# A change to a kernel

A Trainium2 kernel in raw Bass. Each change is traced through the code before it is run; then its result is given, and at the end why.

## The inputs

From the reference program:

~~~python
D_MODEL = 1024
BATCH = 1
SEQ = 512
DEPTH = 1
CHUNK = 64
POOL_WIDTH = 1024
POOL_WINDOWS = (2, 4, 8, 16)
POOL_GROUPS = len(POOL_WINDOWS)
POOL_GROUP_WIDTH = POOL_WIDTH // POOL_GROUPS
HGRN_WIDTH = 1024
HGRN_EXPAND = 128
HGRN_HEADS = HGRN_WIDTH // HGRN_EXPAND
HGRN_HEAD_V = HGRN_WIDTH // HGRN_HEADS
MIX_WIDTH = POOL_WIDTH + HGRN_WIDTH
IN_WIDTH = 2 * POOL_WIDTH + 4 * HGRN_WIDTH
EPS = 1e-6
GRID_W = 64
CTX_LEN = 256
D_MIX = D_MODEL
C_CONV = D_MIX // 2
CONV_K = 31
N_HEADS = 8
QK_NOPE = 64
QK_ROPE = 32
V_DIM = 64
Q_LORA = 384
KV_LORA = 256
D_FF = 2816
FFN_K = 3
Q_BLOCK = 128
ROPE_THETA = 10000.0
LN_EPS = 1e-5
ALPHA = (2 * DEPTH) ** 0.25
BETA = (8 * DEPTH) ** -0.25
D_IN = 2 * C_CONV + Q_LORA + KV_LORA + QK_ROPE
SOFTMAX_SCALE = (QK_NOPE + QK_ROPE) ** -0.5
_drawn_inputs = setup_inputs
def setup_inputs(seed=0):
    out = dict(first_inputs(seed))
    for name, value in second_inputs(seed + 1).items():
        if name != "x":
            out[name + "_2"] = value
    return out
def setup_inputs(seed=0):
    import zlib
    import numpy as np
    out = dict(_drawn_inputs(seed))
    spreads = {}
    factors = {'ada_b': 4.357,
     'pool_scale': 5.366,
     'hgrn_norm_w': 4.186,
     'norm_post_w': 3.524,
     'ctx_2': 7.958,
     'b_ada_2': 3.485,
     'conv_dw_b_2': 8.0,
     'conv_ln_g_2': 7.4,
     'conv_ln_b_2': 40.026,
     'q_norm_g_2': 8.0,
     'kv_norm_g_2': 8.0,
     'b_o_2': 5.389,
     'ln1_b_2': 2.683,
     'ffn_dw_b_2': 8.0,
     'b_down_2': 5.698,
     'ln2_b_2': 2.823}
    for name, (base, spread) in spreads.items():
        noise = np.random.default_rng([zlib.crc32(name.encode()), seed]).standard_normal(out[name].shape)
        drawn = base * np.exp(spread * noise) if base else spread * noise
        out[name] = __import__('jax').numpy.asarray(drawn.astype(out[name].dtype))
    for name, factor in factors.items():
        out[name] = (out[name] * factor).astype(out[name].dtype)
    return out
~~~

## The kernel

This version passes the check below. Parts that the changes do not touch are left out, as marked.

~~~python
import numpy as np
from contextlib import ExitStack
import concourse.bass as bass
from concourse import mybir
F32 = mybir.dt.float32
F32R = mybir.dt.float32r
U8 = mybir.dt.uint8
ALU = mybir.AluOpType
ACTF = mybir.ActivationFunctionType
AX = mybir.AxisListType
MUL, ADD, SUB = ALU.mult, ALU.add, ALU.subtract
S = 512
# ... lines 13 to 25 left out
def stream_layout():
# ... lines 27 to 59 left out
    def rows(name, *tiles):
        w(*[(name, 0, r0, 2, [(c, 512)]) for r0, c in tiles])
# ... lines 62 to 94 left out
    tiles = [(2 * q, c) for c in (0, 512) for q in range(11)]
    for n in range(0, 22, 2):
        rows("w_down_2", *tiles[n:n + 2])
# ... lines 98 to 178 left out
class Banks:
# ... lines 180 to 184 left out
    def take(self, name, at=None):
        i = self.n % len(self.bufs) if at is None else at
        self.n = i + 1
        self.was[name], self.held[i], self.no[name] = self.held[i], name, i
        return self.bufs[i]
# ... lines 190 to 208 left out
NRAW, NW = 3, 4
# ... lines 210 to 276 left out
def build_in(nc, ctx, A, out, consts, masks):
# ... lines 278 to 443 left out
    def halves_of(l, *tiles):
        return [z.rearrange("p (n b) -> p n b", b=1 << l) for z in tiles]
# ... lines 446 to 569 left out
        for nb in range(4, 32):
# ... lines 571 to 637 left out
    def act_prog(e):
        a = Eng(e)
        def split(nb):
            if nb >= len(BLOCKS):
                return
            n, at, size = BLOCKS[nb]
            a.wait_ge(raw_sem(n), n)
            if nb >= NW:
                a.wait_ge(S_.p_blk, nb - NW)
            lo_ = 512 if nb < NW else 0
            a.copy(WH[nb % NW][:, lo_:size], raw_of(n)[:, at + lo_:at + size]).then_inc(S_.a_w, nb)
# ... lines 649 to 676 left out
            elif step == 16:
                a.wait_ge(S_.g_s, ("pow", h))
                a.wait_ge(S_.v_h, ("h", 3))
                for j in range(4):
                    op = a.act(XT[:, h, js(j)], aux.of(("o", h))[:, js(j)], ACTF.Identity, scale=sct(h % 2)[:, 4 + j:5 + j])
                op.then_inc(S_.a_ax, ("o", h))
        def recur(nb):
            for t in range(4):
                for h, step in heads_at(nb, t):
                    hgrn(h, step)
        def gates(h):
            Vb, Kb, Bb, Qb, Gb = head_bufs(h)
            a.act(Kb, main.of(("z", h, 1)), ACTF.Sigmoid).then_inc(S_.a_ev, ("z", h, 1))
            a.wait_ge(S_.v_s, "lb")
            a.wait_ge(S_.a_ev, ("z", h, 1))
            a.act(Bb, Kb, ACTF.Identity, bias=LB[:, h:h + 1], scale=OML[:, h:h + 1])
            a.act(Kb, Kb, ACTF.Identity, bias=OML[:, h:h + 1], scale=LT[:, h:h + 1]).then_inc(S_.a_s, ("k", h))
        def head(h, b):
            Vb, Kb, Bb, Qb, Gb = head_bufs(h)
            z = main.of(("z", h, b))
            a.wait_ge(S_.p_blk, 4 * h + b)
            if h > 1:
                a.wait_ge(S_.p_sm, ("qs", h - 2))
            if b == 0:
                a.copy(Vb, z).then_inc(S_.a_ev, ("z", h, b))
            elif b == 1:
                gates(h)
            elif b == 2:
                a.copy(Qb, z).then_inc(S_.a_ev, ("z", h, b))
            else:
                if h > 1:
                    a.wait_ge(S_.v_ax, ("dg", h - 2))
                a.act(Gb, z, ACTF.Silu).then_inc(S_.a_ev, ("z", h, b))
        a.dma(CR2[0:1, :], A["rows"][0:1, 0:D]).then_inc(S_.c, "c", by=16)
        a.dma(PC[:, :], A["params"][:, :]).then_inc(S_.par, "par", by=16)
        a.dma(IDN[:, :], consts[:, 0:128]).then_inc(S_.idn, "idn", by=16)
        a.wait_ge(S_.g_s, "npow")
        a.act(NM[:, 9:10], NPOW[:, 0:1], ACTF.Silu)
        def x_squares(i):
            a.wait_ge(S_.x[i // 2], "x")
            a.act(NORM2[i // 2], XLT[:, i, :], ACTF.Square, scale=2.0 ** -5, acc=sct(0)[:, i:i + 1]).then_inc(S_.a_s, ("xsq", i))
        x_squares(0)
        for c in range(2):
            a.wait_ge(S_.p_sm, ("c", c))
            op = a.act(ROW["c"][:, 512 * c:512 * c + 512], main.of(("z", 0, 2 + c)), ACTF.Silu)
        op.then_inc(S_.a_s, "c")
        x_squares(2)
        a.wait_ge(S_.v_s, "lt")
        a.act(LT, LT, ACTF.Exp).then_inc(S_.a_s, "lt")
        for i in range(4):
            a.wait_ge(S_.g_s, "xd")
            a.wait_ge(S_.v_s, ("xsq", 3))
            a.act(XLT[:, i, :], XLT[:, i, :], ACTF.Identity, scale=sct(0)[:, 4 + i:5 + i]).then_inc(S_.a_s, ("xs", i))
        def modulated(k):
            a.wait_ge(S_.p_sm, ("xh", k))
            a.wait_ge(S_.v_s, ("a1", k))
            a.act(U[k], aux.of(("xh", k)), ACTF.Identity, bias=M1[:, k:k + 1], scale=A1[:, k:k + 1]).then_inc(S_.a_ax, ("xh", k))
        def h_high(k):
            a.wait_ge(S_.a_ax, ("xh", k))
            a.copy(HH[:, k, :], U[k]).then_inc(S_.a_h, ("h", k))
        modulated(0)
        modulated(1)
        split(0)
        split(1)
        h_high(0)
        h_high(1)
        split(2)
        split(3)
        modulated(2)
        h_high(2)
        a.act(NM[:, 10:11], NPOW[:, 0:1], ACTF.Sigmoid)
        modulated(3)
        h_high(3)
        modulated(4)
        h_high(4)
        modulated(5)
        h_high(5)
        a.dma(MK[:, :], masks[:, :]).then_inc(S_.msk, by=16)
        a.dma(FAC[:, :], consts[:, 640:704]).then_inc(S_.msk, "m", by=16)
        modulated(6)
        h_high(6)
        modulated(7)
        h_high(7)
# ... lines 760 to 767 stand in the diff
        a.copy(head_bufs(0)[4], main.of(("z", 0, 3))).then_inc(S_.a_ev, ("z", 0, 3))
        split(NW + 1)
        split(NW + 2)
        split(NW + 3)
        for step in range(-8, 0):
            hgrn(0, step)
        for h in range(1, 8):
            for b in range(4):
                recur(4 * h + b)
                if h == 1 and b == 0:
                    a.wait_ge(S_.a_ev, ("z", 0, 3))
                    a.act(head_bufs(0)[4], head_bufs(0)[4], ACTF.Silu).then_inc(S_.a_s, "g0")
                    split(4 + NW)
                    split(5 + NW)
                    a.wait_ge(S_.crow, "cr")
                    a.act(ROW["cc"], ROW["cc"], ACTF.Silu)
                    a.act(ROW["c2"], ROW["c2"], ACTF.Silu).then_inc(S_.a_s, "c2")
                    a.wait_ge(S_.p_blk, 4)
                else:
                    if b == 0:
                        head(h - 1, 3)
                    if 4 * h + b == 5:
                        a.wait_ge(S_.p_blk, 5)
                    else:
                        after(4 * h + b)
                if b < 3:
                    head(h, b)
        def mix(kk, src, name, gate=None):
            a.wait_ge(*name)
            if gate:
                a.wait_ge(*gate)
            a.copy(mix_at(kk)[0], src).then_inc(S_.a_h, ("mix", kk))
        def tail(p, m):
            a.wait_ge(S_.v_s, ("pd", p, m))
            if p < 3:
                a.wait_ge(S_.p_blk, {2: 40, 1: 46, 0: 52}[p])
            src = UP[1 + p % 2]
            a.copy(DH[:, m, :], src[:, 16:]).then_inc(S_.a_h, ("d", p, m))
        def pool_gate(p, m, nb):
            after(nb)
            if p == 3:
                a.wait_ge(S_.p_sm, ("qs", 6))
            elif p < 2:
                a.wait_ge(S_.v_h, ("mix", 2 * (p + 2) + 1))
            a.act(GPS[p % 2][:, m, :], main.of(("gp", p, m)), ACTF.Silu).then_inc(S_.a_ev, ("gp", p, m))
        def pool_u(p, m, nb):
            after(nb)
            if m or p < 3:
                was = (p, 0) if m else (p + 1, 1)
                a.wait_ge(S_.v_s, ("pd",) + was)
            else:
                a.wait_ge(S_.p_sm, ("kt", 7))
            a.copy(UP[0][:, 16:], main.of(("u", p, m))).then_inc(S_.a_ev, ("u", p, m))
        def pool_mix(p, m, nb):
            kk = 2 * p + m
            mix(kk, GPS[p % 2][:, m, :], (S_.v_ev if p else S_.v_ax, ("pm", p, m)), None if kk >= 2 else (S_.p_blk, 53))
            split(nb + NW)
        for h in range(2):
            mix(8 + h, XT[:, h, :], (S_.v_ax, ("dg", h)))
        for m in range(2):
            recur(32 + m)
            if m == 0:
                head(7, 3)
            pool_gate(3, m, 32 + m)
        for m in range(2):
            recur(34 + m)
            if m:
                tail(3, 0)
            pool_u(3, m, 34 + m)
        for p, nb in ((2, 36), (1, 42), (0, 48)):
            recur(nb)
            pool_gate(p, 0, nb)
            tail(p + 1, 1)
            recur(nb + 1)
            pool_gate(p, 1, nb + 1)
            pool_u(p, 0, nb + 2)
            for m in range(2):
                pool_mix(p + 1, m, nb + 3 + m)
            tail(p, 0)
            pool_u(p, 1, nb + 5)
# ... lines 848 to 881 left out
        for nb in range(B_OUT, B_OUT + 14):
# ... lines 883 to 1168 left out
        for nb in range(B_O + 1, B_O + 4):
# ... lines 1170 to 1208 left out
        for nb in range(B_DOWN, len(BLOCKS) - NW):
# ... lines 1210 to 1214 left out
            r_square("f", i, 1)
        for c in range(2):
            cs = slice(512 + 256 * c, 768 + 256 * c)
            a.wait_ge(S_.v_st, ("f", "r3", c))
            a.wait_ge(S_.a_st)
            a.act(YG[3][:, 0:256], XLT[:, 3, cs], ACTF.Square, scale=2.0 ** -5, acc=LAST[:, 4 + c:5 + c]).then_inc(S_.a_st, ("f", "q3", c))
    def dve_prog(e):
        v = Eng(e)
        def split(nb):
            if nb >= len(BLOCKS):
                return
            n, at, size = BLOCKS[nb]
            v.wait_ge(S_.a_w, nb)
            i, lo_ = nb % NW, 512 if nb < NW else 0
            v.tt(WL[i][:, lo_:size], raw_of(n)[:, at + lo_:at + size], WH[i][:, lo_:size].bitcast(F32), SUB).then_inc(S_.v_w, nb)
        def after(nb):
            split(nb + NW)
            v.wait_ge(S_.p_blk, nb)
        def dot(n, i, vec):
            _, name, j0, step = LAY[n]
            j = j0 + i * step
            w = raw_of(n)[:, D * i:D * i + D]
            dst, bias = (M1, "ada_b") if name == "ada_w" else (MC if vec == "cc" else M2, "b_ada_2")
            v.wait_ge(raw_sem(n), n)
            v.wait_ge(S_.a_s, "c" if vec == "c" else "c2")
            if vec == "cc":
                v.wait_ge(S_.v_ada)
            last = (i, vec) == dots_of(n)[-1]
            v.put(lambda e: e.tensor_tensor_reduce(
                out=PROD if vec == "cc" else w, in0=w, in1=ROW[vec], scale=1.0, scalar=col(bias, j), op0=MUL, op1=ADD,
                accum_out=dst[:, j:j + 1])).then_inc(S_.v_ada, (name, j, vec), *[("item", n)] * last)
        def dots(nb, t):
            for what in DOTS.get((nb, t), ()):
                dot(*what)
        def diag(dst, cols, n, name):
            for j in range(n):
                op = v.ts(dst[:, js(j)], IDN[:, :], cols[:, j:j + 1], None, MUL)
            op.then_inc(S_.v_s, ("diag", name))
        def lo(dst, src, hi, ready, name):
            v.wait_ge(S_.a_h, ready)
            v.tt(dst, src, hi.bitcast(F32), SUB).then_inc(S_.v_h, name)
        def x_squares(i):
            v.wait_ge(S_.x[i // 2], "x")
            v.dot(NORM2[2], XLT[:, i, :], XLT[:, i, :], MUL, sct(0)[:, i:i + 1], scale=1.0 / D).then_inc(S_.v_s, ("xsq", i))
        x_squares(1)
        v.wait_ge(S_.par, "par")
        hlb = col("hgrn_lower_bounds", 0, 8)
        v.tt(LT, hlb, hlb, SUB).then_inc(S_.v_s, "lt")
        v.wait_ge(S_.v_s, ("xsq", 1))
        x_squares(3)
        v.wait_ge(S_.a_s, ("xsq", 2))
        v.wait_ge(S_.v_s, ("xsq", 3))
        v.ts(sct(0)[:, 8:12], sct(0)[:, 0:4], EPS1, None, ADD).then_inc(S_.v_s, "xv")
        def first_dots(k):
            for i, vec in dots_of(FIRST_ADA[k]):
                dot(FIRST_ADA[k], i, vec)
            v.wait_ge(S_.v_ada, ("ada_w", k, "c"))
            v.stt(A1[:, k:k + 1], M1[:, 8 + k:9 + k], 1.0, col("norm_pre_w", k), ADD, MUL).then_inc(S_.v_s, ("a1", k))
        def h_low_first(*ks):
            for k in ks:
                lo(HL[:, k, :], U[k], HH[:, k, :], ("h", k), ("h", k))
        first_dots(0)
        first_dots(1)
        v.wait_ge(S_.a_s, "lt")
        v.recip(OML, LT).then_inc(S_.v_s)
        v.wait_ge(S_.v_s)
        v.tt(LT, LT, OML, MUL).then_inc(S_.v_s)
        v.wait_ge(S_.v_s)
        v.tt(LB, LT, LT, SUB).then_inc(S_.v_s)
        v.wait_ge(S_.v_s)
        v.ts(LT, LB, 1.0, None, SUB)
        v.ts(OML, LB, -1.0, 1.0, MUL, ADD).then_inc(S_.v_s, "lb")
        split(0)
        split(1)
        first_dots(2)
        split(2)
        split(3)
        for k in (3, 4, 5):
            first_dots(k)
        h_low_first(4)
# ... lines 1295 to 1301 stand in the diff
            def up(l):
                half, blk = 1 << (l - 2), 1 << (l - 1)
                Kv, Qv = halves_of(l - 1, Kb, Qm)
                f = pairs_of(h, l - 1)
                n = 512 // blk
                if l == 2:
                    v.wait_ge(S_.p_sm, ("sc", h, 0))
                else:
                    v.wait_ge(S_.g_s, ("tot", h, l - 1))
                    v.wait_ge(S_.v_s, ("uq", h, l - 1))
                v.wait_ge(S_.a_s, ("xk", h, l - 1))
                v.tt(Kv[:, :, 0:half], Kv[:, :, 0:half], f[:, :, 1:2].broadcast_to([128, n, half]), MUL).then_inc(S_.v_s, ("uk", h, l))
                v.wait_ge(S_.a_s, ("xq", h, l - 1))
                v.tt(Qv[:, :, half:blk], Qv[:, :, half:blk], f[:, :, 0:1].broadcast_to([128, n, half]), MUL)\
                    .then_inc(S_.v_s, ("uq", h, l))
            def sc(l):
                half, blk = (0, 128) if l == 0 else (1 << (l - 1), 1 << l)
                o = AT[:, :].rearrange("p (j n b) -> p j n b", n=128 // blk, b=blk)[:, :, :, half:blk]
                at = 256 * (1 - l % 2)
                bk = aux.of(("sc", h, PIECE[l]))
                d = (bk if l == 0 else bk[:, at:at + 256]).rearrange("p (j n b) -> p j n b", j=4, b=blk - half)
                m = MKv[:, l, :].rearrange("p (j n b) -> p j n b", j=1, b=blk)[:, :, :, half:blk]\
                    .broadcast_to([128, 4, 128 // blk, blk - half])
                v.wait_ge(S_.p_sm, ("sc", h, PIECE[l]))
                if l == 0:
                    v.wait_ge(S_.g_s, ("at0", h))
                    v.wait_ge(S_.msk, "m")
                else:
                    v.wait_ge(S_.v_ax, ("in", h, l - 1))
                v.where(o, m, d).then_inc(S_.v_ax, ("in", h, l), *[("sc", h, PIECE[l])] * (l % 2 == 0))
            if step == -3:
                v.wait_ge(S_.a_s, ("k", h))
                v.wait_ge(S_.a_ev, ("z", h, 2))
                if h == 0:
                    v.wait_ge(S_.v_h, ("h", 3))
                if h > 1:
                    v.wait_ge(S_.p_sm, ("qs", h - 2))
                v.tt(Qm, Qb, Bb, MUL).then_inc(S_.v_s, ("uq", h, 1))
            if -2 <= step < 4:
                up(step + 4)
            if step == 3:
                up(8)
            if step == -1:
                sc(0)
            elif step == 6:
                for l in range(1, 7):
                    sc(l)
                v.wait_ge(S_.p_sm, ("sc", h, 4))
                v.wait_ge(S_.v_ax, ("in", h, 6))
                for odd in range(2):
                    op = v.cp(AT[0:64, :].rearrange("p (j n) -> p j n", n=128)[:, odd:4:2, 64:128],
                              main.of(("s7", h))[64 * odd:64 * odd + 64, 0:128].rearrange("p (j n) -> p j n", n=64))
                op.then_inc(S_.v_ev, ("s7", h))
            elif step == 10:
                v.wait_ge(S_.p_sm, ("kv", h))
                if h:
                    v.wait_ge(S_.p_sm, ("qs", h - 1))
                for c in range(3):
                    kv = aux.of(("kv", h))[:, js(c)]
                    if c == 0:
                        op = v.cp(SS[:, 0, :], kv)
                    else:
                        v.wait_ge(S_.v_s)
                        op = v.stt(SS[:, c, :], SS[:, c - 1, :], totals(h, 8)[:, c:c + 1], kv, MUL, ADD)
                    op.then_inc(S_.v_s, *[("ss", h), ("kv", h)] * (c == 2))
            elif step == 15:
                v.wait_ge(S_.a_s, ("osq", h))
                v.ts(sct(h % 2)[:, 0:4], sct(h % 2)[:, 8:12], 1.0 / 128, EPS1, MUL, ADD).then_inc(S_.v_s, ("st", h))
            elif step == 19:
                v.wait_ge(S_.p_sm, ("dg", h))
                v.wait_ge(*((S_.a_ev, ("z", h, 3)) if h else (S_.a_s, "g0")))
# ... lines 1373 to 1379 stand in the diff
        for n in (1, 2, 3):
            split(NW + n)
        for step in range(-8, 0):
            hgrn(0, step)
        for h in range(1, 8):
            for b in range(4):
                nb = 4 * h + b
                for t in range(4):
                    for h2, step in heads_at(nb, t):
                        hgrn(h2, step)
                    dots(nb, t)
                after(nb)
        def mix_low(kk, src):
            lo(mix_at(kk)[1], src, mix_at(kk)[0], ("mix", kk), ("mix", kk))
        def tail(p, m):
            src, wd = UP[1 + p % 2], 2 << p
            v.wait_ge(S_.g_s, ("us", p, m))
            v.tt(src[:, 16:16 + wd], src[:, 16:16 + wd], FAC[:, 16 * p:16 * p + wd], MUL).then_inc(S_.v_s)
            v.wait_ge(S_.v_s)
            v.stt(src[:, 16:], src[:, 16:], 1.0 / wd, UP[0][:, 16:], MUL, SUB).then_inc(S_.v_s, ("pd", p, m))
            lo(DL[:, m, :], src[:, 16:], DH[:, m, :], ("d", p, m), ("d", p, m))
        def pool_mix(p, m, nb):
            v.wait_ge(S_.p_blk, nb)
            kk = 2 * p + m
            x = GPS[p % 2][:, m, :]
            v.wait_ge(S_.a_ev, ("gp", p, m))
            bks, sem = (main, S_.v_ev) if p else (aux, S_.v_ax)
            v.stt(x, bks.of(("pm", p, m)), col("pool_scale", kk), x, MUL, MUL).then_inc(sem, ("pm", p, m))
            mix_low(kk, x)
            split(nb + NW)
        def with_dots(nb):
            for t in range(4):
                for h, step in heads_at(nb, t) if nb < B_OUT else ():
                    hgrn(h, step)
                dots(nb, t)
        v.wait_ge(S_.v_ada, ("ada_w", 23, "c"))
        v.tt(G1, M1[:, 16:24], col("norm_post_w", 0, 8), MUL).then_inc(S_.v_s, "g1")
        for h in range(2):
            mix_low(8 + h, XT[:, h, :])
        for nb in range(32, 36):
            with_dots(nb)
            if nb == 35:
                tail(3, 0)
            split(nb + NW)
        for p, nb in ((2, 36), (1, 42), (0, 48)):
            with_dots(nb)
            split(nb + NW)
            tail(p + 1, 1)
            with_dots(nb + 1)
            split(nb + 1 + NW)
            with_dots(nb + 2)
            split(nb + 2 + NW)
            for m in range(2):
                pool_mix(p + 1, m, nb + 3 + m)
            with_dots(nb + 5)
            tail(p, 0)
            split(nb + 5 + NW)
        for h in range(2, 8):
            mix_low(8 + h, XT[:, h, :])
        def tile_done(name, i, h, first, second):
            if h and i < 3:
                v.wait_ge(S_.p_sm, (name, i))
            else:
                v.wait_ge(S_.p_blk, second if h else first)
        def gated(i, h):
            hs, col_ = slice(512 * h, 512 * h + 512), slice(4 * h + i, 4 * h + i + 1)
            tile_done("y", i, h, B_OUT + 9, B_OUT + 17)
            if i == 0 and h == 0:
                v.wait_ge(S_.row, "g1")
                v.wait_ge(S_.p_sm, ("qs", 7))
                v.wait_ge(S_.v_s, ("ss", 7))
                v.wait_ge(S_.v_h, ("mix", 15))
                for n in range(2):
                    v.wait_ge(S_.x[2 + n], "x2")
            v.dot(XLT[:, i, hs], y_bank(i, h), G1R[h], MUL, FGY[:, col_]).then_inc(S_.v_st, ("gy", i, h))
            v.wait_ge(S_.v_st, ("gy", i, h))
            v.dot(E0[:, :], XLT[:, i, hs], XT2[:, i, hs], MUL, FXG[:, col_], scale=1.0 / D).then_inc(S_.v_st, ("xg", i, h))
        for nb in range(B_OUT, B_OUT + 14):
            if nb in (B_OUT + 4, B_OUT + 5):
                pool_mix(0, nb - B_OUT - 4, nb)
# ... lines 1460 to 1781 left out
        for nb in range(B_O + 1, B_O + 4):
# ... lines 1783 to 1865 left out
        for nb in range(B_DOWN, len(BLOCKS) - NW):
# ... lines 1867 to 1889 left out
    def pe_prog(e):
        pe = Eng(e)
        def take(name, at=None):
            bk = main.take(name, at)
            if main.before(name) is not None:
                pe.wait_ge(EV, main.before(name))
            return bk
        def take_aux(name, at=None):
            bk = aux.take(name, at)
# ... lines 1899 to 1906 left out
        def spread(name, src, n, ready, bk=None):
            bk = take_aux(name) if bk is None else bk
            pe.wait_ge(S_.v_s, ("diag", ready))
            pe.mm(bk[:, 0:128 * n], ONES[:, :], src[:, 0:128 * n], True, True).then_inc(S_.p_sm, name)
        def tiles(bk, nb, xh, xl, ks, nk, tick=None, first=True, last=True, ready=None, sem=None, w=128, part=None,
                  order=None):
            wh, wl = WH[nb % NW], WL[nb % NW]
            pe.wait_ge(S_.v_w, nb)
            for i, k in enumerate(order or range(nk)):
                if ready:
                    pe.wait_ge(sem or S_.v_h, ready(k))
                op = pe.mm3(bk, wh[:, k * w:(k + 1) * w], wl[:, k * w:(k + 1) * w], xh(k), xl(k),
                            first and i == 0, last and i == nk - 1)
                if i == nk - 1:
                    if part is None:
                        op.then_inc(S_.p_blk, nb)
                    elif part:
                        op.then_inc(S_.p_sm, part)
                if tick and k in ks:
                    tick(ks.index(k))
            return op
        def hh(k):
            return HH[:, k, :]
        def hl(k):
            return HL[:, k, :]
        TK = (1, 3, 5, 7)
# ... lines 1933 to 1942 left out
        zs = [take(("z", 0, b)) for b in range(4)]
# ... lines 1944 to 1952 left out
        def first_high(b, k):
            pe.wait_ge(S_.v_w, b)
            pe.wait_ge(S_.a_h, ("h", k))
            pe.mm(zs[b], WH[b][:, js(k)], hh(k), False, False)
            pe.mm(zs[b], WL[b][:, js(k)], hh(k), False, False)
        def first_low(b, k):
            pe.wait_ge(S_.v_h, ("h", k))
            return pe.mm(zs[b], WH[b][:, js(k)], hl(k), False, k == 7)
# ... lines 1961 to 1984 left out
            for b in range(4):
                first_low(b, k)
        for bs in ((1, 0), (2, 3)):
            for b in bs:
                first_high(b, 7)
            for b in bs:
                first_low(b, 7).then_inc(S_.p_blk, b)
        def hgrn(h, step):
            Vb, Kb, Bb, Qb, Gb = head_bufs(h)
            def sc(bk, l, at, n):
                half, blk = (0, 64) if l == 0 else (1 << (l - 1), 1 << l)
                k, q = (Kb, Qb) if l == 0 else (EW[l - 1], EW[l - 1])
                for c in range(8):
                    cs, rs = slice(64 * c, 64 * c + 64), slice(64 * (c % 2), 64 * (c % 2) + 64)
                    op = pe.mm(bk[rs, at + n * c:at + n * c + n], k[:, cs],
                               q[:, cs].rearrange("p (n b) -> p n b", b=blk)[:, :, half:blk], True, True)
                return op
            def turned_v(h):
                bk = take_aux(("vt", h), 3 if h else 2)
                pe.wait_ge(S_.a_ev, ("z", h, 0))
                for j in range(4):
                    op = pe.tr(bk[:, js(j)], head_bufs(h)[0][:, js(j)], IDN[:, :])
                op.then_inc(S_.p_sm, ("vt", h))
            if step == -7 and h == 0:
                turned_v(0)
            elif step == -3:
                bk = take_aux(("sc", h, 0), 3)
                pe.wait_ge(S_.a_s, ("k", h))
                pe.wait_ge(S_.a_ev, ("z", h, 2))
                sc(bk, 0, 0, 64).then_inc(S_.p_sm, ("sc", h, 0))
            elif step == 5:
                for l in (1, 3, 5):
                    bk = take_aux(("sc", h, PIECE[l]), PIECE[l])
                    pe.wait_ge(S_.a_s, ("xq", h, l + 1))
                    sc(bk, l, 0, 32)
                    sc(bk, l + 1, 256, 32).then_inc(S_.p_sm, ("sc", h, PIECE[l]))
                bk = take(("s7", h), 3)
                pe.wait_ge(S_.a_s, ("xq", h, 7))
                for j in range(4):
                    op = pe.mm(bk[64 * (j % 2):64 * (j % 2) + 64, 64 * (j // 2):64 * (j // 2) + 64], EW[6][:, 128 * j:128 * j + 64],
                               EW[6][:, 128 * j + 64:128 * j + 128], True, True)
                op.then_inc(S_.p_sm, ("sc", h, 4))
                bk = take_aux(("kt", h), 0)
                pe.wait_ge(S_.v_s, ("uk", h, 8))
                for j in range(4):
                    op = pe.tr(bk[:, js(j)], Kb[:, js(j)], IDN[:, :])
                op.then_inc(S_.p_sm, ("kt", h))
            elif step == 9:
                if h < 7:
                    turned_v(h + 1)
                bk = take_aux(("o", h), 0)
                pe.wait_ge(S_.a_ax, ("vt", h))
                pe.wait_ge(S_.v_ax, ("in", h, 6))
                pe.wait_ge(S_.v_ev, ("s7", h))
                for j in range(4):
                    pe.mm(bk[:, js(j)], AT[:, js(j)], Vb[:, js(j)], j == 0, False, True)
                kv = take_aux(("kv", h), 1)
                pe.wait_ge(S_.a_ax, ("kt", h))
                for j in range(3):
                    op = pe.mm(kv[:, js(j)], KDT[:, js(j)], Vb[:, js(j)], True, True)
                op.then_inc(S_.p_sm, ("kv", h))
            elif step == 13:
                bk = aux.of(("o", h))
                pe.wait_ge(S_.v_s, ("ss", h))
                for j in range(1, 4):
                    op = pe.mm(bk[:, js(j)], QM[h % 2][:, js(j)], SS[:, j - 1, :], False, j == 3, True)
                op.then_inc(S_.p_sm, ("qs", h))
            elif step == 18:
                bk = take_aux(("dg", h), 0)
                pe.wait_ge(S_.a_ax, ("o", h))
                for j in range(4):
                    op = pe.tr(bk[:, js(j)], XT[:, h, js(j)], IDN[:, :])
                op.then_inc(S_.p_sm, ("dg", h))
        for h in range(1, 8):
            for b in range(4):
                nb = 4 * h + b
                def tick(t):
                    if nb == 4 and t == 0:
                        hgrn(0, -7)
                    if nb == 4 and t == 1:
# ... lines 2065 to 2071 stand in the diff
        def pool_tiles(name, nb):
            def tick(t):
                for h, step in heads_at(nb, t):
                    hgrn(h, step)
            tiles(take(name, (nb - 4) % 3 if nb < 38 else None), nb, hh, hl, TK, 8, tick)
        for m in range(2):
            pool_tiles(("gp", 3, m), 32 + m)
        for m in range(2):
            pool_tiles(("u", 3, m), 34 + m)
        for p, nb in ((2, 36), (1, 42), (0, 48)):
            for m in range(2):
                pool_tiles(("gp", p, m), nb + m)
            pool_tiles(("u", p, 0), nb + 2)
            for m in range(2):
                pool_mix(p + 1, m, nb + 3 + m)
            pool_tiles(("u", p, 1), nb + 5)
        def rows(bks, nb, xs, first, last, which=range(4), done=True):
            wh, wl = WH[nb % NW], WL[nb % NW]
            pe.wait_ge(S_.v_w, nb)
            for q, (xh, xl, ready) in enumerate(xs):
                cs = slice(512 * q, 512 * q + 512)
                pe.wait_ge(*ready)
                for i in which:
                    op = pe.mm3(bks[i], xh[:, js(i)], xl[:, js(i)], wh[:, cs], wl[:, cs], first and q == 0, last and q == 1)
            if done:
                op.then_inc(S_.p_blk, nb)
            return op
        def by_token(bks, blocks, name, turn=None):
            for i in range(4):
                for nb, xs in blocks:
                    if turn and i == 3 and nb == blocks[-1][0]:
                        turn()
                    op = rows(bks, nb, xs, False, nb == blocks[-1][0], (i,), i == 3)
                if i < 3:
                    op.then_inc(S_.p_sm, (name, i))
        def mixes(k):
            return [(*mix_at(kk % 16), (S_.v_h, ("mix", kk % 16))) for kk in (k, k + 1)]
        def turned(name, *cols):
            for n, z in enumerate(cols):
                op = pe.tr(aux.of(name)[0:8, js(n)], z, IDN[:, :])
            op.then_inc(S_.p_sm, name)
        ys = [take(("y", i, 0)) for i in range(3)] + [take_aux(("y", 3, 0))]
        at = aux.no[("y", 3, 0)]
        for n, k in enumerate((4, 6, 8, 2, 10, 12, 14, 0)):
            if n == 4:
                for m in range(2):
                    pool_mix(0, m, B_OUT + 4 + m)
            rows(ys, B_OUT + n + 2 * (n >= 4), mixes(k), n == 0, n == 7)
            if n == 0:
                take_aux("g1t")
                pe.wait_ge(S_.v_s, "g1")
                turned("g1t", G1)
        ys = [take(("y", 0, 1))] + [take_aux(("y", i, 1), (at + 4 - i) % 4) for i in (1, 2, 3)]
        for n in range(4):
            if n == 3:
                for q in range(4):
                    name = "hct", q
                    bk = take(name) if q < 3 else take_aux(name, at)
                    pe.wait_ge(S_.a_s, "xcn")
                    for k in (2 * q, 2 * q + 1):
                        for i in range(2):
                            op = pe.tr(bk[:, 256 * (k % 2) + 128 * i:256 * (k % 2) + 128 * i + 128], XC[:, i, js(k)], IDN[:, :])
                    op.then_inc(S_.p_sm, name)
            rows(ys, B_OUT + 10 + n, mixes(2 + 2 * n), n == 0, False)
        by_token(ys, [(B_OUT + 14 + n, mixes(k)) for n, k in enumerate((10, 12, 14, 0))], "y")
        def turn_tiles(stage, c, src, ready, banks):
            for q, at in banks.items():
                name = stage + "t", q, c
                bk = take(name) if at is None else take_aux(name, at)
                for k in (2 * q, 2 * q + 1):
                    for n in range(2):
                        i = 2 * c + n
                        pe.wait_ge(S_.v_s, (ready, i))
                        op = pe.tr(bk[:, 256 * (k % 2) + 128 * n:256 * (k % 2) + 128 * n + 128], src[:, i, js(k)], IDN[:, :])
                op.then_inc(S_.p_sm, (stage + "t", q, c))
        def halves(first, names, stage, turn):
            bks = [take(name) for name in names]
            for c in range(2):
                cs = slice(256 * c, 256 * c + 256)
                for k in range(8):
# ... lines 2152 to 2167 left out
        bk = take("kvc")
        for m in range(2):
            if m:
                turn_tiles("h2", 0, XLT, "x1", {3: ybk[0]})
            tiles(bk[:, NCTX * m:NCTX * m + NCTX], 74 + m, hch, hcl, (), 8, ready=lambda k: ("hc", k), part="kvc" if m else False)
        halves(72, [("u2", 0, 0), ("u2", 0, 1), ("kv", 0)], "h2",
               lambda: turn_tiles("h2", 1, XLT, "x1", {0: ybk[2], 1: at, 2: ybk[1], 3: ybk[0]}))
        tiles(take(("kv", 1)), 75, hh, hl, (), 8)
        tiles(take(("kr", 0)), 76, hh, hl, (), 8, part=False)
        tiles(take(("kr", 1))[:, 0:NCTX], 76, hch, hcl, (), 8)
# ... lines 2178 to 2181 left out
        def tick(k):
# ... lines 2183 to 2188 left out
        tiles(take(("cq", 0)), 77, hh, hl, range(8), 8, tick)
        spread(("rkd", 1), OT, 2, ("rkd", 1))
        for m in (1, 2):
            tiles(take(("cq", m)), 77 + m, hh, hl, (), 8)
        def tick(k):
# ... lines 2194 to 2197 left out
        tiles(take(("u2", 1, 0)), 80, hh, hl, range(8), 8, tick)
        tiles(take(("u2", 1, 1)), 81, hh, hl, range(8), 8, lambda k: spread("rqd", DG, 4, "rqd") if k == 3 else None)
        for nb in range(82, 86):
            tiles(take(("u2", (nb - 78) // 2, nb % 2)), nb, hh, hl, (), 8)
        def query(h, at=None):
            tiles(take(("q", h), at), QUERY_BLOCK[h], lambda k: CH[:, k, :], lambda k: CL[:, k, :], (), 3,
                  ready=lambda k: ("cq", k))
        def keys(p, at=(None, None)):
            for part, (lo_, hi) in enumerate(((NCTX, NKEY), (0, NCTX))):
                pe.wait_ge(S_.v_h, ("ck", 1, 1))
                tiles(take(("k", p, part), at[part])[:, 0:hi - lo_], KEY_BLOCK[p], lambda k: CKH[:, k, lo_:hi],
                      lambda k: CKL[:, k, lo_:hi], (), 2, part=None if part else False)
        def value_tiles(g, q, at=None):
            nb = VALUE_BLOCK[g]
            wh, wl = WH[nb % NW], WL[nb % NW]
            bk = take(("v", g, q), at)
# ... lines 2214 to 2231 left out
        def scores(h, t):
            bk = take(("s", h, t), t % 2)
# ... lines 2234 to 2309 left out
        ys = [take(("oy", i, 0), i) for i in range(4)]
# ... lines 2311 to 2330 left out
        for i in range(3, 44):
            tiles(take(("up", i // 2, i % 2)), B_UP + i, hh, hl, (), 8)
# ... lines 2333 to 2337 left out
        ys = [take(("fy", i, 1)) for i in range(4)]
        half = [ys[3], None]
        def last_rows(nb, xs, c, first, last):
            wh, wl = WH[nb % NW], WL[nb % NW]
            for q, (xh, xl, ready) in enumerate(xs):
                pe.wait_ge(*ready)
# ... lines 2344 to 2456 left out
~~~

## The check

Each version is built for the chip and then run in the instruction-level simulator with its race detector on. The run must end, and the outputs must be finite and agree with the reference within bounds. A version can fail by a data race, a semaphore race, a deadlock, NaN or inf, wrong values, a read of memory that it has not written, or a refusal by the build. The simulator fills memory that was never written with NaN and refuses most reads of bytes that still belong to an earlier tile. The race detector takes semaphore waits and drains, with what follows from them, as order. Queue order serves between TensorE's matmuls and transposes, except in the row-tile case below; on another engine it does not order a compute instruction's write after an earlier compute instruction's read, whatever the distance. It also counts as data races, when nothing orders them, two engines on one PSUM bank and 32-partition quadrant, reads included; two matmuls from different row tiles of one tiling mode into one bank and quadrant; and two Pool instructions in which different Q7 cores both read or both write the same 16 partitions, the cores being counted from each operand's start partition. A wait on an engine's compute instruction covers its earlier compute instructions. Most reads of SBUF or PSUM bytes last written under another tensor's name are refused, padding included.

## Change 1, to the kernel above

~~~diff
--- before.py
+++ after.py
@@ -760,8 +760,8 @@
         a.wait_ge(S_.v_h, ("h", 3))
         a.dma(ROW["cc"], A["rows"][:, D:2 * D]).then_inc(S_.crow, by=16)
         a.dma(ROW["c2"], A["rows"][:, 2 * D:3 * D]).then_inc(S_.crow, "cr", by=16)
+        split(NW)
         head(0, 0)
-        split(NW)
         head(0, 1)
         head(0, 2)
         a.wait_ge(S_.p_blk, 3)
@@ -1295,7 +1295,9 @@
         first_dots(6)
         h_low_first(5)
         first_dots(7)
-        h_low_first(6, 7, 0, 1, 2, 3)
+        h_low_first(6, 7, 0, 1)
+        split(NW)
+        h_low_first(2, 3)
         def hgrn(h, step):
             Vb, Kb, Bb, Qb, Gb = head_bufs(h)
             Qm = QM[h % 2]
@@ -1373,7 +1375,6 @@
                 v.stt(XT[:, h, :], aux.of(("dg", h)), col("hgrn_norm_w"), Gb, MUL, MUL)\
                     .then_inc(S_.v_ax, ("dg", h))
         first = LATER_ADA[0]
-        split(NW)
         dot(first, 0, "c")
         dot(first, 1, "c")
         v.wait_ge(S_.msk, "m")
@@ -2065,7 +2066,11 @@
                         hgrn(0, -3)
                     for h2, step in heads_at(nb, t):
                         hgrn(h2, step)
-                tiles(take(("z", h, b), (nb - 4) % 3), nb, hh, hl, TK, 8, tick)
+                if nb == 4:
+                    tiles(take(("z", h, b), 0), nb, hh, hl, (5, 7, 1, 3), 8, tick, ready=lambda k: ("h", k),
+                          order=(4, 5, 6, 7, 0, 1, 2, 3))
+                else:
+                    tiles(take(("z", h, b), (nb - 4) % 3), nb, hh, hl, TK, 8, tick)
         def pool_mix(p, m, nb):
             tiles(take(("pm", p, m)) if p else take_aux(("pm", p, m)), nb, lambda k: DH[:, k, :], lambda k: DL[:, k, :], (), 2,
                   ready=lambda k: ("d", p, k))
~~~

### Trace

1. Hunks in the diff's order.
   - ACT program: `split(NW)`, that is split(4), moves ahead of `head(0, 0)`. It touches WH[0], raw block 4, and semaphores `a_w` and `p_blk`.
   - DVE program: `h_low_first(6, 7, 0, 1, 2, 3)` becomes `h_low_first(6, 7, 0, 1)`, `split(NW)`, `h_low_first(2, 3)`. It touches HL, WL[0], `v_h` and `v_w`.
   - DVE program, later: the old `split(NW)` before the first `dot(first, 0, "c")` is removed.
   - PE program: block 4 gets `order=(4, 5, 6, 7, 0, 1, 2, 3)`, ticks at ks (5, 7, 1, 3), and a wait on `("h", k)` per k, with main bank 0.

2. ACT, split(4) by hand. NW = 4, so `nb >= NW` holds. The waits are `raw_sem(n)`, with n from `BLOCKS[nb]`, and `S_.p_blk, 0`; `lo_` is 0; the copy goes to WH[0] and increments `a_w` under 4. The next call, `head(0, 0)`, also waits on `p_blk, 0` and copies main ("z", 0, 0) to Vb. Does the swap free WH[0] too early? No: PE's last read of WH[0] for block 0 is `first_low(0, 7)`, which carries `.then_inc(S_.p_blk, b)` with b = 0, and that wait is in split itself.

3. What stands in front of ACT's split(4)? The context lines of the first hunk give the queue order: `a.wait_ge(S_.v_h, ("h", 3))`, the DMA into ROW["cc"], the DMA into ROW["c2"], then `split(NW)`. ACT executes its stream in order, so the copy that increments `a_w` to block 4 cannot start until `v_h` reaches the count of ("h", 3).

4. Who increments ("h", 3) on `v_h`? In `h_low_first`, `lo(HL[:, k, :], U[k], HH[:, k, :], ("h", k), ("h", k))` ends in `.then_inc(S_.v_h, name)` on the Vector engine. The order of first-phase increments is now 4, 5, 6, 7, 0, 1, then split(4), then 2, 3. So ("h", 3) is the eighth increment of this series, and only six have been made when DVE reaches split(4).

5. DVE, split(4). Its first wait is `v.wait_ge(S_.a_w, nb)` with nb = 4. That increment comes only from ACT's `a.copy(WH[nb % NW]...).then_inc(S_.a_w, nb)`. The earlier ones, for blocks 0 to 3, were made by split(0) to split(3) after `modulated(1)` and `h_high(1)`, and do not meet a wait named 4. DVE is blocked there until ACT's split(4) copy is complete.

6. Does the circle close? DVE waits for `a_w` 4 before lo(2) and lo(3). ACT waits for `v_h` ("h", 3) before the copy that gives `a_w` 4. Neither wait has another source in the printed lines. Before the change, DVE's split(4) stood after all eight lo calls, and ACT's wait could be met. The swap in ACT's hunk moves split(4) only past `head(0, 0)`, not ahead of the `("h", 3)` wait, so it does not help. The cycle is of two instruction streams and depends on no timing.

7. A second path: ACT's split(4) also needs `p_blk` 0, which needs `first_low(0, 7)`. Bank zs[0] must hold low parts for k = 2 and 3 as well, and `first_low(b, k)` waits on `v_h` ("h", k). Lines 1961 to 1984 are left out, so the place of those calls is not printed. Nothing rests on it, since step 6 is enough.

8. PE block 4. With `order`, i = 0 gives k = 4 with the start flag and i = 7 gives k = 3 with the last flag and `p_blk` 4. `ks.index` of 5, 7, 1, 3 gives ticks 0, 1, 2, 3 in that order. The bank is 0, equal to (4 - 4) % 3. The per-k waits follow DVE's order 4..7, 0..3, so HL[2] and HL[3] would be guarded. The slice `wh[:, k * w:(k + 1) * w]` is still indexed by k, so weights and rows match. No fault here.

9. The removed late split(4) on DVE: its waits were just `a_w` 4, and WL[0]'s earlier reader is covered through ACT's `p_blk` 0 wait. The following `dot(first, 0, "c")` has its own `raw_sem` and `a_s` waits. This closes as to data.

10. Ranking: the only fault found is the cycle of step 6, met on every schedule. ACT would sit at the `("h", 3)` wait, DVE at `a_w` 4, and PE would then starve for ("h", 2) or ("h", 3). The forecast is a deadlock.

Verdict before the run: it deadlocks (chance of passing: 2 in 100).

### Result

The version deadlocked.

~~~text
DeadlockException: Deadlock detected!
simulate(): machine quiescent with 20 timeline(s) still parked — deadlock:
  core 0 I-2579: parked on SemWait { wait: SyncWait { sync_type: semaphore, id: 125, ant_name: Some("a_ev"), wait_mode: sem_ge_imm, wait_value: Some(1), wait_reg: None }, receive_overhead_ns: 12 }
  core 0 I-325: parked on SemWait { wait: SyncWait { sync_type: semaphore, id: 132, ant_name: Some("a_s"), wait_mode: sem_ge_imm, wait_value: Some(9), wait_reg: None }, receive_overhead_ns: 35 }
  core 0 I-724: parked on SemWait { wait: SyncWait { sync_type: semaphore, id: 130, ant_name: Some("v_h"), wait_mode: sem_ge_imm, wait_value: Some(8), wait_reg: None }, receive_overhead_ns: 4 }
[cut]
~~~

## Why change 1 failed

Another version passed the same check. Against the failing version:

~~~diff
--- before.py
+++ after.py
@@ -757,11 +757,11 @@
         h_high(6)
         modulated(7)
         h_high(7)
+        split(NW)
+        head(0, 0)
         a.wait_ge(S_.v_h, ("h", 3))
         a.dma(ROW["cc"], A["rows"][:, D:2 * D]).then_inc(S_.crow, by=16)
         a.dma(ROW["c2"], A["rows"][:, 2 * D:3 * D]).then_inc(S_.crow, "cr", by=16)
-        split(NW)
-        head(0, 0)
         head(0, 1)
         head(0, 2)
         a.wait_ge(S_.p_blk, 3)
~~~

The ACT and Vector streams wait on each other. In the failing version DVE makes the `("h", k)` increments of `v_h` for k = 4, 5, 6, 7, 0, 1, then enters `split(NW)`, whose first wait is `v.wait_ge(S_.a_w, nb)` for block 4. Only ACT's `split(NW)` copy makes that increment, and it stands behind `a.wait_ge(S_.v_h, ("h", 3))`. ("h", 3) is the eighth increment and comes after DVE's split. The message shows this wait: I-724 is parked on `v_h` with value 8. DVE's own wait on `a_w` is not in the printed part.

The other two waits shown likely follow from the cycle. `a_ev` at 1 is likely PE taking bank 0 back from ("z", 0, 0), which `head(0, 0)` would evacuate. `a_s` at 9 fits ("k", 0), counted through the printed ACT increments.

The repair puts `split(NW)` and `head(0, 0)` ahead of the `v_h` wait. Moving the split breaks the cycle, so this is a cure. The head moves with it and frees bank 0 earlier. The rule comes from the code: each wait stands before the increment that the other needs. A chip would be harmed too, because the Trainium skill's page on debugging hangs names an unsatisfiable set of semaphore waits as a usual cause.

The trace in hindsight. The forecast was right, and steps 3 to 6 decided it; the value 8 in the message confirms the eighth increment of step 4.

Step 5, "after `modulated(1)` and `h_high(1)`": split(0) and split(1) stand before `h_high(0)`; only split(2) and split(3) follow `h_high(1)`.

Step 7, "must hold low parts for k = 2 and 3 as well": blocks 0 to 3 are split from column 512, so WH and WL serve k = 4 to 7. The repaired version passes with `p_blk` 0 needed before lo(2), which settles that doubt. The step also leaned on left-out lines.

Step 10, "PE would then starve for ("h", 2) or ("h", 3)": block 4's `pe.wait_ge(S_.v_w, nb)` comes before any such wait, and likely the bank 0 take earlier still.

To carry over. When a split or copy is moved earlier on the consuming engine, list every wait that stands in front of its producer on the other engine, and check that none needs an increment the consumer now makes later.
